# A change to a kernel

A Trainium2 kernel in raw Bass. Each change is traced through the code before it is run; then its result is given, and at the end why.

## The inputs

From the reference program:

~~~python
D_MODEL = 1024
BATCH = 1
SEQ = 1024
DEPTH = 2
PLE_DIM = 256
N_HEADS_DIFF = 4
DIFF_HEAD_DIM = 128
DIFF_HALF = DIFF_HEAD_DIM // 2
N_HEADS_FOX = 4
FOX_HEAD_DIM = 128
DIFF_W = N_HEADS_DIFF * DIFF_HEAD_DIM
FOX_W = N_HEADS_FOX * FOX_HEAD_DIM
MIX_W_EVEN = DIFF_W + FOX_W
EVEN_IN = 3 * DIFF_W + 3 * FOX_W + N_HEADS_FOX
Q_BLOCK = 128
GLA_HEADS = 4
GLA_DK = (D_MODEL // 2) // GLA_HEADS
GLA_DV = D_MODEL // GLA_HEADS
GLA_LOWRANK = 16
GLA_GATE_NORM = 16.0
GLA_CHUNK = 64
MIX_W_ODD = GLA_HEADS * GLA_DV
ODD_IN = 2 * GLA_HEADS * GLA_DK + 2 * GLA_HEADS * GLA_DV + GLA_LOWRANK
D_FF = 4 * D_MODEL
EPS = 1e-6
N_EVEN = (DEPTH + 1) // 2
N_ODD = DEPTH // 2
kernel_name = "hybrid_diff_fox_gla_trunk"
_drawn_inputs = setup_inputs
def setup_inputs(seed: int = 0) -> dict:
    key = jax.random.key(seed)
    ks = jax.random.split(key, 32)
    def nrm(k, shape, scale):
        return jax.random.normal(k, shape, jnp.float32) * scale
    def gain(k, shape):
        return 1.0 + 0.02 * jax.random.normal(k, shape, jnp.float32)
    return {
        "x": nrm(ks[0], (BATCH, SEQ, D_MODEL), 1.0),
        "p": nrm(ks[1], (DEPTH, BATCH, SEQ, PLE_DIM), 1.0),
        "norm_mix": gain(ks[2], (DEPTH, D_MODEL)),
        "norm_mlp": gain(ks[3], (DEPTH, D_MODEL)),
        "norm_ple": gain(ks[4], (DEPTH, D_MODEL)),
        "norm_final": gain(ks[5], (D_MODEL,)),
        "even_w_in": nrm(ks[6], (N_EVEN, D_MODEL, EVEN_IN), D_MODEL ** -0.5),
        "even_b_f": jax.random.uniform(ks[7], (N_EVEN, N_HEADS_FOX), jnp.float32, 1.0, 4.0),
        "lam_q1": nrm(ks[8], (N_EVEN, DIFF_HALF), 0.1),
        "lam_k1": nrm(ks[9], (N_EVEN, DIFF_HALF), 0.1),
        "lam_q2": nrm(ks[10], (N_EVEN, DIFF_HALF), 0.1),
        "lam_k2": nrm(ks[11], (N_EVEN, DIFF_HALF), 0.1),
        "diff_subln": gain(ks[12], (N_EVEN, DIFF_HEAD_DIM)),
        "even_w_o": nrm(ks[13], (N_EVEN, MIX_W_EVEN, D_MODEL), MIX_W_EVEN ** -0.5),
        "odd_w_in": nrm(ks[14], (N_ODD, D_MODEL, ODD_IN), D_MODEL ** -0.5),
        "odd_w_gk": nrm(ks[15], (N_ODD, GLA_LOWRANK, GLA_HEADS * GLA_DK), GLA_LOWRANK ** -0.5),
        "odd_b_gk": nrm(ks[16], (N_ODD, GLA_HEADS * GLA_DK), 0.1),
        "gla_onorm": gain(ks[17], (N_ODD, GLA_DV)),
        "odd_w_o": nrm(ks[18], (N_ODD, MIX_W_ODD, D_MODEL), MIX_W_ODD ** -0.5),
        "w_up": nrm(ks[19], (DEPTH, D_MODEL, D_FF), D_MODEL ** -0.5),
        "w_down": nrm(ks[20], (DEPTH, D_FF, D_MODEL), D_FF ** -0.5),
        "w_ple_gate": nrm(ks[21], (DEPTH, D_MODEL, D_MODEL), D_MODEL ** -0.5),
        "w_ple_proj": nrm(ks[22], (DEPTH, PLE_DIM, D_MODEL), PLE_DIM ** -0.5),
    }
def setup_inputs(seed=0):
    import zlib
    import numpy as np
    out = dict(_drawn_inputs(seed))
    spreads = {}
    factors = {'norm_ple': 49.634,
     'norm_final': 7.282,
     'lam_k1': 8.0,
     'lam_q2': 8.0,
     'diff_subln': 5.114,
     'odd_b_gk': 3.101,
     'gla_onorm': 30.901,
     'norm_mlp': 2.786}
    for name, (base, spread) in spreads.items():
        noise = np.random.default_rng([zlib.crc32(name.encode()), seed]).standard_normal(out[name].shape)
        drawn = base * np.exp(spread * noise) if base else spread * noise
        out[name] = __import__('jax').numpy.asarray(drawn.astype(out[name].dtype))
    for name, factor in factors.items():
        out[name] = (out[name] * factor).astype(out[name].dtype)
    return out
~~~

## The kernel

This version passes the check below. Parts that the changes do not touch are left out, as marked.

~~~python
from contextlib import ExitStack
import concourse.bass as bass
from concourse import mybir
from concourse.alu_op_type import AluOpType as ALU
F32 = mybir.dt.float32
F32R = mybir.dt.float32r
I32 = mybir.dt.int32
ACT = mybir.ActivationFunctionType
AX = mybir.AxisListType.X
ds = bass.ds
P = 128
D = 1024
SEQ = 1024
KT = D // P
HALF = SEQ // 2
# ... lines 16 to 27 left out
DIFF_HEADS = 4
GLA_HEADS = 4
# ... lines 30 to 35 left out
SIG_GATE1 = SIG_MIX1 + 4 * GLA_HEADS
LAM_INIT = 0.8 - 0.6 * 1.0
MASKED = -1.0e30
LOW_ROW = 32
GATE_ROWS = LOW_ROW + DIFF_HEADS
SUB_LAG = DIFF_HEADS
O_ORDER = [0, 1, 2, 4, 5, 6, 3, 7]
# ... lines 43 to 49 stand in the diff
    def __init__(self, counts, units):
        left = KT * units - sum(counts)
        assert left >= 0, left
        self.counts = list(counts[:-1]) + [counts[-1] + left]
        self.units = units
    def complete(self, point):
        return sum(self.counts[:point]) // KT
# ... lines 57 to 66 left out
class Idx:
    def __init__(self, c, terms=()):
        self.c, self.terms = c, tuple(terms)
    def __add__(self, n):
        if isinstance(n, Idx):
            return Idx(self.c + n.c, self.terms + n.terms)
        return Idx(self.c + n, self.terms)
    def times(self, m):
        return Idx(self.c * m, [(k * m, r) for k, r in self.terms])
    def half(self):
        return Idx(self.c // 2, [(k // 2, r) for k, r in self.terms])
    @property
    def parity(self):
        assert all(k % 2 == 0 for k, _ in self.terms)
        return self.c % 2
    def at(self, add=0):
        v = self.c + add
        for k, r in self.terms:
            v = r * k + v
        return v
    def cols(self, n, scale=None, add=0):
        s = self.times(n if scale is None else scale)
        return ds(s.at(add), n)
class Chain:
    def __init__(self, eng, sem):
        self.eng, self.sem, self.base, self.n = eng, sem, Idx(0), 0
    def link(self, ins):
        self.n += 1
        ins.then_inc(self.sem, 1)
        self.eng.wait_ge(self.sem, self.base.at(self.n))
    def enter(self, reg, steps, start=0):
# ... lines 98 to 115 left out
PLAN = [plan_layer(0), plan_layer(1)]
# ... lines 117 to 168 left out
def build_trunk(nc, x_t, p_t, panels, folds, gains, b_f, lam_vec, g_sub, w_gk, b_gk, g_on, out_t):
# ... lines 170 to 173 left out
    with ctx:
# ... lines 175 to 183 left out
        def sb(name, shape, dt=F32):
            return ctx.enter_context(nc.sbuf_tensor(name, shape, dt))
        def sem(name):
            return ctx.enter_context(nc.semaphore(name))
# ... lines 188 to 192 left out
        a_hi, a_lo, p_raw, pp = m["a_hi"], m["a_lo"], m["p_raw"], m["pp"]
# ... lines 194 to 209 left out
        b_hi, b_lo, o_raw, pt_hi, pt_lo = m["b_hi"], m["b_lo"], m["o_raw"], m["pt_hi"], m["pt_lo"]
# ... lines 211 to 224 left out
        wraw = sb("wraw", [P, 2, KT, P])
        whi = sb("whi", [P, 2, KT, P], F32R)
        wlo = sb("wlo", [P, 2, KT, P], F32R)
        rstd = sb("rstd", [P, SEQ])
        m = overlay([("sumsq", [P, 2, HALF], F32)],
                    [("q2_rest", [P, SEQ], F32R)])
        sumsq, q2_rest = m["sumsq"], m["q2_rest"]
        m = overlay([("zt", [P, 2, HALF], F32), ("zs", [P, 2, HALF], F32)],
                    [("cm", [P, SEQ], F32R), ("q1_rest", [P, SEQ], F32R)])
        zt, zs, cm, q1_rest = m["zt"], m["zs"], m["cm"], m["q1_rest"]
        ones = sb("ones", [P, P])
# ... lines 236 to 241 left out
        gcol = sb("gcol", [P, 7 * KT])
# ... lines 243 to 253 left out
        SEL = 36
        EB = 40
        EPSC = 60
        MARK = 50
        gemm_ps = ctx.enter_context(nc.psum_tensor("gemm_ps", [P, 2, HALF], F32))
        s_ps = ctx.enter_context(nc.psum_tensor("s_ps", [P, 2, SEQ], F32))
# ... lines 260 to 268 left out
        w_loaded = [sem("w_loaded0"), sem("w_loaded1")]
        w_hi_ready, w_lo_ready = sem("w_hi_ready"), sem("w_lo_ready")
        unit_ready, unit_free = sem("unit_ready"), sem("unit_free")
        x_hi_ready, x_lo_ready = sem("x_hi_ready"), sem("x_lo_ready")
        sq_ready, sq_added = sem("sq_ready"), sem("sq_added")
        norm_sum, norm_ms, norm_root = sem("norm_sum"), sem("norm_ms"), sem("norm_root")
# ... lines 275 to 293 left out
        h_spilled, p_loaded, out_stored = sem("h_spilled"), sem("p_loaded"), sem("out_stored")
        p_hi_ready, p_lo_ready = sem("p_hi_ready"), sem("p_lo_ready")
        sig_ready, h_ready, o_gated = sem("sig_ready"), sem("h_ready"), sem("o_gated")
        final_ready, final_gp = sem("final_ready"), sem("final_gp")
# ... lines 298 to 358 left out
        def late_part(name, kk):
# ... lines 360 to 364 left out
            if name == "T4" and kk < 2:
                return zt[:, kk]
            return hid_raw[:, {("T2", 3): 0, ("T3", 3): 1, ("T4", 2): 2, ("T4", 3): 0}[name, kk]]
        def piece(o, half):
            return h[:, o, half_cols(half)]
        def taken_at(layer, s, j):
            return BLOCKS * SUBS * layer + TAKEN.index((s, j)) + 1
        def t_made(layer, s, name):
# ... lines 373 to 378 stand in the diff
        def _(sp):
            def load_panel(p):
                if not (isinstance(p.at(), int) and p.at() < 2):
                    sp.wait_ge(w_lo_ready, p.at(-1))
                sp.dma_start(wraw[:, p.parity].rearrange("p k m -> p (k m)"),
                             panels[p.cols(1)].rearrange("a p n -> p (a n)")).then_inc(w_loaded[p.parity], 16)
            def load_panels(first, count):
# ... lines 386 to 388 left out
                with sp.Fori(0, count // 2) as i:
                    for s in range(2):
                        load_panel(Idx(first + s, [(2, i)]))
            for layer, st in enumerate(PLAN):
                if layer == 0:
                    sp.dma_start(h[:, 0, half_cols(1)], x_t[0, :, half_cols(1)]).then_inc(x_loaded[0], 16)
                    load_panel(Idx(0))
                    load_panel(Idx(1))
                    for o in range(2, KT, 2):
                        sp.dma_start(h[:, o], x_t[o]).then_inc(x_loaded[o], 16)
# ... lines 399 to 401 left out
                def wo_and_residual(o, first):
                    if first and layer == 1:
                        sp.wait_ge(gla_o, GLA_HEADS * NQT)
                        sp.wait_ge(h_spilled, 16 * KT)
# ... lines 406 to 408 left out
                    if first and layer == 0:
                        sp.wait_ge(scores_ready, task(Idx(HEADS - 1), NQT - 1, 0, False).at(1))
                    if not (first and layer == 1):
                        residual(o, first)
                def residual(o, first):
                    src = x_t if layer == 0 else h_dram
                    for s in range(2):
                        if not (first and layer == 0):
                            sp.wait_ge(h_loaded[s], (o.half() + 4 * layer).times(16).at())
# ... lines 418 to 420 left out
                if layer == 0:
                    sp.wait_ge(o_evacuated, 4 * HEADS + 1)
                with sp.Fori(1, KT // 2) as i:
                    wo_and_residual(Idx(0, [(2, i)]), False)
                def load_raw(n):
# ... lines 426 to 432 left out
                    first, size = fold_offset(layer, n), P * pieces_of(n)
# ... lines 434 to 437 left out
                def store(n, i, src, count, stored):
                    sp.wait_ge(hid_ready, 4 * (UPS * layer + n) + count)
                    sp.dma_start(hid_dram[n, i], src).then_inc(stored, 16)
                def load_hidden(s, name):
                    if s == 0:
                        sp.wait_ge(up_lo_ready, len(UP_LO) * (layer + 1))
                        sp.wait_ge(up_t3_ready, 4 * (layer + 1))
                    elif name == "B11":
                        sp.wait_ge(hid_lo_ready, taken_at(layer, s - 1, X_BLOCK.index("T2")))
                        sp.wait_ge(t_ready, t_made(layer, s - 1, "T4"))
                    else:
                        last = {"B12": "T3", "B22": "B22", "B21": "T4"}[name]
                        sp.wait_ge(hid_lo_ready, taken_at(layer, s - 1, X_BLOCK.index(last)))
# ... lines 451 to 453 left out
                    sp.wait_ge(stored, 16 * (number + 1))
                    sp.dma_start(hid_raw[:, B_RAW[name]], hid_dram[s, B_RAW[name]]).then_inc(raw_loaded[name], 16)
# ... lines 456 to 472 left out
                for n in range(UPS, TURNS):
                    s = n - UPS + 2
                    if n + 2 < TURNS:
                        load_raw(n + 2)
                    if s < SUBS:
                        for name in ("B11", "B12", "B22", "B21"):
# ... lines 479 to 493 stand in the diff
                nc.tensor.matmul(out, hi_w, hi_x, start=start, stop=False, skip_group_check=True)
                nc.tensor.matmul(out, hi_w, lo_x, start=False, stop=False, skip_group_check=True)
                return nc.tensor.matmul(out, lo_w, hi_x, start=False, stop=stop, skip_group_check=True)
            def norm_sums(n, out=s_ps[:, 0]):
                for half in range(2):
                    pe.wait_ge(sq_added, 16 * n + 15 + half)
                    nc.tensor.matmul(out[:, half_cols(half)], ones[:], sumsq[:, half], start=True,
                                     stop=True).then_inc(norm_sum, 1)
            def unit(p, half, hi, lo, x_base=None, k_order=range(KT), places=range(KT), half_major=False):
                s, u = p.parity, p.times(2) + half
                if 0 in places:
                    if half == 0:
                        pe.wait_ge(w_lo_ready, p.at(1))
                    if not (isinstance(u.at(), int) and u.at() < 2):
                        pe.wait_ge(unit_free, u.at(-1))
# ... lines 509 to 514 left out
                if KT - 1 in places:
                    last.then_inc(unit_ready, 1)
# ... lines 517 to 529 left out
            def stage(p, count, hi, lo, x_base=None, norm=None, k_order=range(KT), begun=0, half_major=False):
                if x_base is not None:
                    for s in range(2):
                        first = s == 0
                        panel(p + s, hi, lo, x_base if first else None, norm if first else None,
                              k_order if first else range(KT), begun if first else 0, half_major)
                    p, count = p + 2, count - 2
                with pe.Fori(0, count // 2) as i:
                    for s in range(2):
                        panel(p + Idx(s, [(2, i)]), hi, lo)
            def attention(hd, diff, share):
# ... lines 541 to 548 left out
                def scores(i, mp):
# ... lines 550 to 552 left out
                    for c0 in range(0, keys, HALF):
# ... lines 554 to 557 left out
                        if diff:
                            k_both = k_pair[mp][:, c0:c1]
                            nc.tensor.matmul(out, q_twice[mp][:, qs], k_both, start=True, stop=False,
                                             skip_group_check=True)
                            nc.tensor.matmul(out, q_rest[mp][:, qs], k_both, start=False, stop=False,
                                             skip_group_check=True)
# ... lines 564 to 702 left out
            def rest_of_layer(layer):
# ... lines 704 to 717 left out
                def fold_turn(n):
                    t, count = turn_of(layer, n), pieces_of(n)
                    down = n >= UPS
                    for j, (_, _, name, start) in enumerate(FOLD):
                        out = BANKS[n % 2][name]
                        pe.wait_ge(blk_lo_ready, BLOCKS * t + j + 1)
                        if j == 0 and n == 1:
                            pe.wait_ge(unit_free, 2 * st["gate"])
                            pe.wait_ge(norm_ms, 2 * (st["norm"] + 1) + 2)
# ... lines 727 to 751 left out
                for j in range(4):
                    p = st["ple"] + j
                    s = p % 2
                    pe.wait_ge(w_lo_ready, p + 1)
# ... lines 756 to 760 left out
                    for e in range(2):
                        if j:
                            pe.wait_ge(unit_free, 2 * p + e - 1)
                        for b in range(2):
                            for k in range(2):
                                o = k * HALF + (2 * e + b) * P
                                last = product(s_ps[:, 1 - e, half_cols(b)], wh[:, o:o + P], wl[:, o:o + P],
                                               a_hi[:, 4 + k, half_cols(half)], a_hi[:, 6 + k, half_cols(half)],
# ... lines 769 to 775 stand in the diff
                if k == KT - 1:
                    norm_sums(st["norm"])
                for p in range(2):
                    if k == 0:
                        pe.wait_ge(w_lo_ready, p + 1)
                    for half in range(2):
                        pe.wait_ge(x_lo_ready, 2 * k + half + 1)
                        out = gemm_ps[:, half] if p == 0 else to_ps[:, half_cols(half)]
                        last = product(out, whi[:, p, k], wlo[:, p, k], a_hi[:, k, half_cols(half)],
                                       a_lo[:, k, half_cols(half)], k == 0, k == KT - 1)
                        if k == KT - 1:
                            last.then_inc(unit_ready, 1)
            pe.wait_ge(ph_ready, 1)
            for n, out in enumerate((s_ps[:, 1], gemm_ps[:].rearrange("p h n -> p (h n)"))):
                p = st["heads"] + 1 + n
                pe.wait_ge(w_lo_ready, p + 1)
                if n:
                    pe.wait_ge(unit_free, 2)
                for half in range(2):
                    for k in range(KT):
                        last = product(out[:, half_cols(half)], whi[:, p % 2, k], wlo[:, p % 2, k],
                                       a_hi[:, k, half_cols(half)], a_lo[:, k, half_cols(half)], k == 0, k == KT - 1)
                    last.then_inc(unit_ready, 1)
# ... lines 799 to 803 left out
            st = PLAN[1]
            panel(Idx(st["mix"]), a_hi, a_lo, Idx(st["x_mix"]), st["norm"])
            gk_sums(Idx(0))
            p = Idx(st["heads"])
            for j in range(4):
                panel(p + j, a_hi, a_lo)
            gla_head(Idx(0), GLA_SHARE[8], p + 4, p + 1, True)
            with pe.Fori(1, GLA_HEADS - 1) as i:
                hd = Idx(0, [(1, i)])
                gla_head(hd, GLA_SHARE[12], hd.times(6) + (st["heads"] + 2), hd.times(6) + (st["heads"] - 1), True)
# ... lines 814 to 820 stand in the diff
            gp.dma_start(gcol[:], gains).then_inc(gains_loaded, 16)
            gp.dma_start(colc[:, GSUB:GSUB + 1], g_sub).then_inc(const_loaded, 16)
            gp.dma_start(colc[0:GATE_ROWS, BF:BF + 1], b_f).then_inc(const_loaded, 16)
            gp.dma_start(colc[:, BGK:BGK + GLA_HEADS], b_gk).then_inc(const_loaded, 16)
            gp.dma_start(colc[:, GON:GON + 2], g_on).then_inc(const_loaded, 16)
            gp.dma_start(wgk_all[:], w_gk).then_inc(const_loaded, 16)
            gp.dma_start(lam_in, lam_vec.rearrange("a n -> (a n)").partition_broadcast(P)).then_inc(const_loaded, 16)
            steps.link(nc.gpsimd.memset(ident[:], 0.0))
            steps.link(nc.gpsimd.affine_select(out=ident[:], in_=ident[:], compare_op=ALU.not_equal, fill=1.0,
                                               base=0, pattern=[[-1, P]], channel_multiplier=1))
            steps.link(nc.gpsimd.memset(colc[:, SEL:SEL + DIFF_HEADS], 0.0))
            for row in (0, LOW_ROW):
                sel = colc[:, SEL:SEL + DIFF_HEADS]
                steps.link(nc.gpsimd.affine_select(out=sel, in_=sel, compare_op=ALU.not_equal, fill=1.0, base=-row,
                                                   pattern=[[-1, DIFF_HEADS]], channel_multiplier=1))
            steps.link(nc.gpsimd.memset(mask_f, 0.0))
            nc.gpsimd.affine_select(out=mask_f, in_=mask_f, compare_op=ALU.is_ge, fill=MASKED,
                                    base=0, pattern=[[-1, P]], channel_multiplier=1).then_inc(gp_const, 1)
            def add_squares(n, o, half):
                a = o.times(2) + (16 * n + half)
                gp.wait_ge(sq_ready, a.at(1))
                return a
            def tile_squares(n, o, first):
                for half in range(2):
                    a = add_squares(n, o, half)
                    if first:
                        if n >= 1:
                            gp.wait_ge(norm_sum, 2 * n)
                        nc.gpsimd.tensor_copy(sumsq[:, half], zs[:, half]).then_inc(sq_added, 1)
                    else:
                        gp.wait_ge(sq_added, a.at(-1))
                        nc.gpsimd.tensor_tensor(sumsq[:, half], sumsq[:, half], zs[:, half],
                                                ALU.add).then_inc(sq_added, 1)
            def all_squares(n, after=None):
                tile_squares(n, Idx(0), True)
                if after:
                    after(Idx(0))
                with gp.Fori(1, KT) as o:
                    tile_squares(n, Idx(0, [(1, o)]), False)
                    if after:
                        after(Idx(0, [(1, o)]))
# ... lines 862 to 876 left out
            for layer, st in enumerate(PLAN):
# ... lines 878 to 929 left out
                def t3_lo(kk):
                    gp.wait_ge(up_hi_ready, len(UP_ORDER) * layer + UP_ORDER.index((4, kk)) + 1)
                    hi, lo = up_block(4, kk)
                    nc.gpsimd.tensor_tensor(lo, late_part("T3", kk), hi, ALU.subtract).then_inc(up_t3_ready, 1)
# ... lines 934 to 953 left out
                for n in range(TURNS):
# ... lines 955 to 971 left out
                    if n == LAST - 1:
                        for o in range(2):
                            tile_squares(st["norm"] + 2, Idx(o), o == 0)
                for o in range(2, KT):
                    tile_squares(st["norm"] + 2, Idx(o), False)
                def spill(o):
# ... lines 978 to 991 stand in the diff
            A = nc.scalar.activation
            eps = colc[:, EPSC:EPSC + 1]
            def w_hi(p):
                if p.at() is not None and isinstance(p.at(), int) and p.at() >= PANELS:
                    return
                act.wait_ge(w_loaded[p.parity], p.half().times(16).at(16))
                if not (isinstance(p.at(), int) and p.at() < 2):
                    act.wait_ge(unit_ready, p.times(2).at(-2))
                A(whi[:, p.parity], wraw[:, p.parity], ACT.Copy).then_inc(w_hi_ready, 1)
            def finish(n, o, half, next_hi):
                a = o.times(2) + (16 * n + half)
                src = h[:, o.cols(1), half_cols(half)].rearrange("p a n -> p (a n)")
                if not (isinstance(a.at(), int) and a.at() < 2):
                    act.wait_ge(sq_added, a.at(-1))
                if next_hi is not None:
                    A(next_hi[:, o.cols(1), half_cols(half)].rearrange("p a n -> p (a n)"), src, ACT.Copy,
                      scale=gcol[:, o.cols(1, add=KT * n)]).then_inc(x_hi_ready, 1)
                A(zs[:, half], src, ACT.Square).then_inc(sq_ready, 1)
            def ln_exp_tables():
                nc.scalar.preload_act_table_set("natural_log_exp_and_others")
            def norm_root_of(n, src=s_ps[:, 0]):
                for half in range(2):
                    act.wait_ge(norm_sum, 2 * n + half + 1)
                    r = rstd[:, half_cols(half)]
                    A(r, src[:, half_cols(half)], ACT.Ln, scale=1.0 / D, bias=eps).then_inc(norm_ms, 1)
                    act.wait_ge(norm_ms, 2 * n + half + 1)
                    A(r, r, ACT.Exp, scale=-0.5).then_inc(norm_root, 1)
# ... lines 1019 to 1025 left out
            def split_k(hd, mp):
                act.wait_ge(unit_free, hd.times(6).at(6))
                own = map_rows(mp)
                A(k_pair[mp][own], k_raw[own], ACT.Copy)
            def split_q(mp):
                own = map_rows(mp)
                A(q_twice[mp][own], q_raw[own], ACT.Copy).then_inc(qk_hi_ready, 1)
            def second_q(mp):
                own, other = map_rows(mp), map_rows(1 - mp)
                A(q_twice[mp][other], q_raw[own], ACT.Copy).then_inc(q_second_ready, 1)
# ... lines 1036 to 1045 left out
            def split_gates(hd):
                A(cm[0:GATE_ROWS], c_row[0:GATE_ROWS], ACT.Copy,
                  scale=colc[0:GATE_ROWS, hd.cols(1, add=SEL - DIFF_HEADS)]).then_inc(cm_hi_ready, 1)
# ... lines 1049 to 1181 left out
            def rest_of_layer(layer):
# ... lines 1183 to 1256 left out
                def next_hi(o, half):
# ... lines 1258 to 1265 left out
                    A(b_hi[:, o, half_cols(half)], piece(o, half), ACT.Copy,
                      scale=g(st["norm"] + 2, o)).then_inc(x_hi_ready, 1)
# ... lines 1268 to 1298 left out
                for n in range(TURNS):
                    for j in range(BLOCKS):
# ... lines 1301 to 1324 left out
                        if n == LAST and j == 4:
                            act.wait_ge(fold_done, BLOCKS * turn_of(layer, LAST) + 3)
                            w_hi(Idx(st["gate"]))
# ... lines 1328 to 1331 left out
                w_hi(Idx(st["gate"] + 1))
                act.wait_ge(p_loaded, 16 * (layer + 1))
                A(a_hi[:, 4:6], p_raw[:], ACT.Copy).then_inc(p_hi_ready, 1)
                for o in range(KT):
                    for half in range(2):
                        tail_square(o, half)
                norm_root_of(st["norm"] + 2, to_ps)
                def sigmoid(p, o, half):
                    act.wait_ge(unit_free, p.times(2).at(half + 1))
                    act.wait_ge(sq_added, (o.times(2) + (16 * (st["norm"] + 3) + half)).at(-1))
                    A(zs[:, half], zt[:, half], ACT.Sigmoid).then_inc(sig_ready, 1)
# ... lines 1343 to 1354 stand in the diff
                for j in range(1, 5):
# ... lines 1356 to 1369 stand in the diff
            ln_exp_tables()
            w_hi(Idx(0))
            act.wait_ge(gains_loaded, 16)
            for o in range(KT):
                for half in range(2):
                    act.wait_ge(x_first if (o, half) == (0, 0) else x_loaded[o], 16)
                    finish(0, Idx(o), half, a_hi)
                if o == 0:
                    w_hi(Idx(1))
            act.wait_ge(gp_const, 1)
            A(ident_r[:], ident[:], ACT.Copy)
            A(mask_r[:], mask_f, ACT.Copy)
            act.wait_ge(const_ready, 1)
            A(negones_r[:], ones[:], ACT.Copy, scale=-1.0).then_inc(ph_ready, 1)
            w_hi(Idx(2))
            norm_root_of(0)
            act.wait_ge(const_ready, 2)
            A(colc[:, LAM1:LAM1 + 2], colc[:, LAM1:LAM1 + 2], ACT.Exp).then_inc(lam_exp, 1)
# ... lines 1388 to 1406 left out
            with act.Fori(1, GLA_HEADS - 1) as i:
# ... lines 1408 to 1413 left out
            act.wait_ge(unit_ready, 2 * st["wo"])
            for half in range(2):
                for o in range(KT):
                    if half == 0 and o == KT - 2:
                        output_gate(Idx(st["heads"] + 23), (1,))
                    if o == KT - 1:
                        act.wait_ge(o_gated, half + 1)
                    split_o(o_raw1, Idx(o), (half,))
# ... lines 1422 to 1427 stand in the diff
            V = nc.vector
            def w_lo(p):
                if isinstance(p.at(), int) and p.at() >= PANELS:
                    return
                dve.wait_ge(w_hi_ready, p.at(1))
                V.tensor_tensor(wlo[:, p.parity], wraw[:, p.parity], whi[:, p.parity],
                                ALU.subtract).then_inc(w_lo_ready, 1)
            def tile_of(t, o, half):
                return t[:, o.cols(1), half_cols(half)].rearrange("p a n -> p (a n)")
            def split_lo(n, o, half, x, hi, lo):
                dve.wait_ge(x_hi_ready, x.at(1))
                V.scalar_tensor_tensor(tile_of(lo, o, half), tile_of(h, o, half), gcol[:, o.cols(1, add=KT * n)],
                                       tile_of(hi, o, half), ALU.mult, ALU.subtract).then_inc(x_lo_ready, 1)
            def norm_scale(n):
                dve.wait_ge(norm_root, 2 * n + 2)
            def bank(half, rows=P):
                return gemm_ps[0:rows, half]
            def evacuate_raw(hd, u, src=None, weights=True):
# ... lines 1446 to 1448 left out
                dve.wait_ge(unit_ready, p.times(2).at(half + 1))
                dst = (q_raw, k_raw, v_t)[u // 2][:, half_cols(half)]
                if u < 2:
                    V.scalar_tensor_tensor(dst, src, colc[:, hd.cols(1, add=QS)],
                                           rstd[:, half_cols(half)], ALU.mult, ALU.mult).then_inc(unit_free, 1)
                else:
                    V.tensor_tensor(dst, src, rstd[:, half_cols(half)], ALU.mult).then_inc(unit_free, 1)
# ... lines 1456 to 1461 left out
            def q_rest_of(mp):
                own = map_rows(mp)
                V.tensor_tensor(q_rest[mp][own], q_raw[own], q_twice[mp][own],
                                ALU.subtract).then_inc(qk_lo_ready, 1)
# ... lines 1466 to 1617 left out
            def last_gates(p):
# ... lines 1619 to 1625 left out
                def gate(half):
                    dve.wait_ge(sig_ready, SIG_GATE1 - 2 + half + 1)
                    steps.link(V.tensor_tensor(zt[:, half], zt[:, half], zs[:, half], ALU.mult))
                    o = o_raw1[:, KT - 1, half_cols(half)]
                    V.scalar_tensor_tensor(o, o, colc[:, GON + 1:GON + 2], zt[:, half], ALU.mult,
                                           ALU.mult).then_inc(o_gated, 1)
                    dve.wait_ge(o_gated, half + 1)
# ... lines 1633 to 1644 left out
            def gla_head(hd, share, first, following):
# ... lines 1646 to 1701 left out
                V.tensor_tensor(dec[:].rearrange("p (c n) -> p c n", n=P),
                                b[:, :, P - 1:P].to_broadcast([P, NQT, P]), b, ALU.subtract).then_inc(dec_in, 1)
# ... lines 1704 to 1706 left out
                for c in range(NQT):
# ... lines 1708 to 1717 left out
                    V.tensor_copy(o_raw1[:, hd.times(2).cols(2, scale=1), c * P:(c + 1) * P],
                                  s_ps[:, c % 2, 0:DV].rearrange("p (t n) -> p t n", n=P)).then_inc(gla_o_free, 1)
# ... lines 1720 to 1729 left out
                steps.link(last)
                take(len(share.counts))
            def pairs(count, body, links=0):
                with dve.Fori(0, count // 2) as i:
                    steps.enter(i, links)
# ... lines 1735 to 1740 stand in the diff
                    return gcol[:, KT * n + o:KT * n + o + 1]
                def t_part(name, kk):
                    n, e, o = st["norm"] + 1, 2 * kk, 2 * kk + 1
                    done = 16 * layer
                    first, minus, col = {"T1": (piece(e, 1), G_PART, g(n, e)),
# ... lines 1746 to 1754 left out
                    V.scalar_tensor_tensor(late_part(name, kk), first, col, minus, ALU.mult,
                                           ALU.subtract).then_inc(up_t_ready, 1)
                def up_lo(j, kk):
                    name, (hi, lo) = X_BLOCK[j], up_block(j, kk)
                    dve.wait_ge(up_hi_ready, len(UP_ORDER) * layer + UP_ORDER.index((j, kk)) + 1)
                    if name in B_RAW:
                        o, half = 2 * kk + (name != "B11"), int(name == "B22")
                        V.scalar_tensor_tensor(lo, piece(o, half), g(st["norm"] + 1, o), hi, ALU.mult,
                                               ALU.subtract).then_inc(up_lo_ready, 1)
                    else:
                        V.tensor_tensor(lo, late_part(name, kk), hi, ALU.subtract).then_inc(up_lo_ready, 1)
                def w_blk_lo(n, j):
                    dve.wait_ge(blk_hi_ready, BLOCKS * turn_of(layer, n) + j + 1)
                    V.tensor_tensor(flat(blk(wlo, layer, n, j)), w_src(n, j), flat(blk(whi, layer, n, j)),
                                    ALU.subtract).then_inc(blk_lo_ready, 1)
# ... lines 1770 to 1773 left out
                def up_out(n, j):
# ... lines 1775 to 1778 left out
                    if j == 2:
                        dve.wait_ge(c11_stored, 16 * up)
                        if n == 0:
                            dve.wait_ge(norm_root, 2 * (st["norm"] + 1) + 2)
                        V.scalar_tensor_tensor(C11, b["A"], 0.0, rstd[:, half_cols(0)], ALU.max,
                                               ALU.mult).then_inc(fold_read, 1)
# ... lines 1785 to 1795 left out
                        V.tensor_tensor(C12[n % 2], b["D"], C12[n % 2], ALU.add).then_inc(fold_read, 1)
# ... lines 1797 to 1815 left out
                            V.tensor_copy(u2, b["A"]).then_inc(fold_read, 1)
                        else:
                            V.tensor_tensor(u2, b["A"], u2, ALU.add).then_inc(fold_read, 1)
# ... lines 1819 to 1834 left out
                        V.tensor_tensor(out, b["A" if j == 2 else "E" if j == 6 else "D"], out, ALU.add).then_inc(fold_read, 1)
# ... lines 1836 to 1918 left out
                w_lo(Idx(st["gate"] + 1))
                n = st["norm"] + 3
                dve.wait_ge(p_hi_ready, layer + 1)
                V.tensor_tensor(a_hi[:, 6:8], p_raw[:], a_hi[:, 4:6], ALU.subtract).then_inc(p_lo_ready, 1)
                norm_scale(n - 1)
                def gate_in(p, half):
                    dve.wait_ge(unit_ready, p.times(2).at(half + 1))
                    V.tensor_tensor(zt[:, half], bank(half), rstd[:, half_cols(half)], ALU.mult).then_inc(unit_free, 1)
                def gate_out(o, half):
                    g = o.times(2) + half
                    dve.wait_ge(sig_ready, g.at((0 if layer == 0 else SIG_GATE1) + 1))
                    steps.link(V.tensor_tensor(zt[:, half], zs[:, half], tile_of(pp, o, half), ALU.mult))
                    V.tensor_tensor(tile_of(h, o, half), tile_of(h, o, half), zt[:, half], ALU.add).then_inc(h_ready, 1)
# ... lines 1932 to 1938 stand in the diff
                        if half == 0:
                            next_lo(o + (-1), 1)
# ... lines 1941 to 1947 stand in the diff
                for j in range(4):
                    for e in range(2):
                        o = 4 * (j % 2) + 2 * e
                        dve.wait_ge(unit_ready, 2 * (st["ple"] + j) + e + 1)
                        V.tensor_copy(pp[:, o:o + 2, half_cols(j // 2)],
                                      s_ps[:, 1 - e].rearrange("p (a n) -> p a n", n=HALF)).then_inc(unit_free, 1)
                    w_lo(Idx(st["ple"] + j + 2))
                for half in range(2):
# ... lines 1956 to 1961 stand in the diff
                    for s in range(2):
                        gate(Idx(s, [(2, i)]))
                    steps.leave(KT // 2 - 2, 4)
                for o in (KT - 2, KT - 1):
                    gate(Idx(o))
                next_lo(Idx(KT - 1), 1)
            V.memset(ones[:], 1.0).then_inc(const_ready, 1)
# ... lines 1969 to 1971 left out
            steps.link(V.memset(colc[:, ONE:ONE + 1], 1.0))
            dve.wait_ge(gains_loaded, 16)
            w_lo(Idx(0))
            for o in range(KT):
                for half in range(2):
                    split_lo(0, Idx(o), half, Idx(2 * o + half), a_hi, a_lo)
                    dve.wait_ge(sq_ready, 2 * o + half + 1)
                    if o == 0:
                        V.tensor_copy(sumsq[:, half], zs[:, half]).then_inc(sq_added, 1)
                    else:
                        dve.wait_ge(sq_added, 2 * o + half - 1)
                        V.tensor_tensor(sumsq[:, half], sumsq[:, half], zs[:, half], ALU.add).then_inc(sq_added, 1)
# ... lines 1984 to 1997 left out
            for half in range(2):
                dve.wait_ge(unit_ready, half + 1)
                V.tensor_tensor(prob[0:F, 0, half_cols(half)], bank(half, F), rstd[0:F, half_cols(half)],
                                ALU.mult).then_inc(unit_free, 1)
            for u in range(2):
                evacuate_raw(Idx(0), u, to_ps[:, half_cols(u)])
            dve.wait_ge(unit_free, 2)
# ... lines 2005 to 2030 left out
            for half in range(2):
                dve.wait_ge(unit_ready, 2 * st["mix"] + half + 1)
                V.tensor_tensor(gl_t[0:LOWRANK, half_cols(half)], bank(half, LOWRANK), rstd[0:LOWRANK, half_cols(half)],
                                ALU.mult).then_inc(unit_free, 1)
# ... lines 2035 to 2037 left out
            steps.link(V.memset(resets[:], 1.0))
            steps.link(V.memset(resets[:, 0:SEQ:P], 0.0))
# ... lines 2040 to 2047 left out
            with dve.Fori(1, GLA_HEADS - 1) as i:
                hd = Idx(0, [(1, i)])
                links = 2 + 1 + 1 + 1 + 8
                steps.enter(i, links, 1)
                gla_head(hd, GLA_SHARE[12], hd.times(6) + (st["heads"] + 2), True)
                steps.leave(GLA_HEADS - 2, links)
# ... lines 2054 to 2065 stand in the diff
    from concourse.bass_utils import run_bass_kernel_spmd
    a = {k: np.asarray(v) for k, v in inputs.items()}
    def panel(w):
        k, n = w.shape
        return w.reshape(k // P, P, n // P, P).transpose(2, 1, 0, 3).reshape(n // P, P, -1)
    def padded(w):
# ... lines 2072 to 2079 left out
    def layer_tail(w_o, i):
        parts = [panel(w_o)]
        proj = a["w_ple_proj"][i].reshape(2, P, 2, HALF).transpose(2, 1, 0, 3).reshape(2, P, -1)
        gate = panel(a["w_ple_gate"][i])
# ... lines 2084 to 2096 left out
    def gate(hd):
        g = 4 * W + hd * DV
        return [cols(odd, g), cols(odd, g + P)]
# ... lines 2100 to 2120 left out
    args.append(nc.dram_tensor("out_t", [KT, P, SEQ], F32, kind="ExternalOutput").ap())
# ... lines 2122 to 2125 left out
~~~

## The check

Each version is built for the chip and then run in the instruction-level simulator with its race detector on. The run must end, and the outputs must be finite and agree with the reference within bounds. A version can fail by a data race, a semaphore race, a deadlock, NaN or inf, wrong values, a read of memory that it has not written, or a refusal by the build. The simulator fills memory that was never written with NaN and refuses most reads of bytes that still belong to an earlier tile. The race detector takes semaphore waits and drains, with what follows from them, as order. Queue order serves between TensorE's matmuls and transposes, except in the row-tile case below; on another engine it does not order a compute instruction's write after an earlier compute instruction's read, whatever the distance. It also counts as data races, when nothing orders them, two engines on one PSUM bank and 32-partition quadrant, reads included; two matmuls from different row tiles of one tiling mode into one bank and quadrant; and two Pool instructions in which different Q7 cores both read or both write the same 16 partitions, the cores being counted from each operand's start partition. A wait on an engine's compute instruction covers its earlier compute instructions. Most reads of SBUF or PSUM bytes last written under another tensor's name are refused, padding included.

## Change 1, to the kernel above

~~~diff
--- before.py
+++ after.py
@@ -43,7 +43,14 @@
 PANELS_MIX = 1 + 3 * HEADS
 PANELS_LAYER = PANELS_MIX + KT + 4 + KT
 PANELS = 2 * PANELS_LAYER
-FINAL_GP = 2
+LATE = 4
+GROUPS_LATE = [(0, HALF), (HALF, HALF // 2), (HALF + HALF // 2, HALF // 2)]
+LATE_UNITS = LATE * len(GROUPS_LATE)
+FIRST_LATE = PANELS - LATE
+LATE_SQUARES = 16 * 6 + 2 * (KT - LATE)
+SCALED = {7: (0, 1), 8: (2, 3), 9: (4, 5), 10: (6, 7)}
+def late_tile(k):
+    return (KT - LATE + k % LATE,) + GROUPS_LATE[k // LATE]
 GROUPS = [1 if i < 4 else 2 for i in range(NQT)]
 GROUPS_HEAD = sum(GROUPS)
 class Share:
@@ -373,6 +380,12 @@
             return 4 * (SUBS * layer + s) + T_COUNT[name]
         def turned(i, g, diff):
             return s_ps[:, i % 2, HALF:SEQ] if g and not diff else to_ps[:, 0:HALF]
+        def late_hi(k):
+            return a_hi[:, k]
+        def late_lo(k):
+            return a_hi[:, LATE + k]
+        def group_cols(t, n):
+            return t.rearrange("p h n -> p (h n)")[:, GROUPS_LATE[n][0]:sum(GROUPS_LATE[n])]
         def half_cols(half):
             return slice(half * HALF, (half + 1) * HALF)
         @block.sync
@@ -479,15 +492,12 @@
                             load_hidden(s, name)
                 sp.wait_ge(blk_lo_ready, BLOCKS * turn_of(layer, LAST))
                 load_panels(st["gate"], 4 + KT)
-            for half in range(2):
+            for n, (c, size) in enumerate(GROUPS_LATE):
                 for o in range(0, KT, 2):
-                    if o < KT - FINAL_GP:
-                        sp.wait_ge(final_ready, (KT - FINAL_GP) * half + o + 2)
-                    else:
-                        sp.wait_ge(final_gp, FINAL_GP * half + o - (KT - FINAL_GP) + 2)
-                    sp.dma_start(out_t[o:o + 2, :, half_cols(half)].rearrange("a p n -> p a n"),
-                                 h[:, o:o + 2, half_cols(half)]).then_inc(out_stored, 16)
-            sp.wait_ge(out_stored, 16 * KT)
+                    sp.wait_ge(final_ready, KT * n + o + 2)
+                    sp.dma_start(out_t[o:o + 2, :, c:c + size].rearrange("a p n -> p a n"),
+                                 h[:, o:o + 2, c:c + size]).then_inc(out_stored, 16)
+            sp.wait_ge(out_stored, 16 * KT // 2 * len(GROUPS_LATE))
         @block.tensor
         def _(pe):
             def product(out, hi_w, lo_w, hi_x, lo_x, start, stop):
@@ -769,7 +779,7 @@
                                                k == 0, k == 1)
                         last.then_inc(unit_ready, 1)
                 panel(Idx(st["gate"] + 5), b_hi, b_lo)
-                stage(Idx(st["gate"] + 6), KT - 2, b_hi, b_lo)
+                stage(Idx(st["gate"] + 6), KT - 2 - (LATE if layer else 0), b_hi, b_lo)
             st = PLAN[0]
             pe.wait_ge(const_ready, 1)
             for k in range(KT):
@@ -814,7 +824,30 @@
             gla_head(Idx(3), GLA_SHARE[6], Idx(st["heads"] + 20), Idx(st["heads"] + 17), False)
             panel(Idx(st["heads"] + 23), a_hi, a_lo)
             rest_of_layer(1)
-            norm_sums(6)
+            def late_sums(n):
+                last = n == len(GROUPS_LATE) - 1
+                c, size = GROUPS_LATE[n]
+                out = s_ps[:, 0, c:c + size]
+                pe.wait_ge(sq_added, LATE_SQUARES + LATE * (n + 1) - last)
+                ins = nc.tensor.matmul(out, ones[:], group_cols(sumsq[:], n), start=True, stop=not last,
+                                       skip_group_check=True)
+                if last:
+                    pe.wait_ge(sq_ready, LATE_SQUARES + LATE_UNITS)
+                    ins = nc.tensor.matmul(out, ones[:], zs[:, (LATE_UNITS - 1) % 2, 0:size], start=False, stop=True,
+                                           skip_group_check=True)
+                ins.then_inc(norm_sum, 1)
+            for k in range(LATE_UNITS):
+                _, c, size = late_tile(k)
+                pe.wait_ge(w_lo_ready, FIRST_LATE + k % LATE + 1)
+                pe.wait_ge(unit_free, 2 * FIRST_LATE + k - 1)
+                for kk in range(KT):
+                    w = slice(kk * P, (kk + 1) * P)
+                    last = product(gemm_ps[:, k % 2, 0:size], late_hi(k % LATE)[:, w], late_lo(k % LATE)[:, w],
+                                   b_hi[:, kk, c:c + size], b_lo[:, kk, c:c + size], kk == 0, kk == KT - 1)
+                last.then_inc(unit_ready, 1)
+                if k % LATE == 1 and k > LATE:
+                    late_sums(k // LATE - 1)
+            late_sums(len(GROUPS_LATE) - 1)
         @block.gpsimd
         def _(gp):
             steps = Chain(gp, g_step)
@@ -978,14 +1011,16 @@
                     gp.wait_ge(h_ready, o.times(2).at(2))
                     gp.dma_start(h_dram[o.cols(1)].rearrange("a p n -> p (a n)"),
                                  h[:, o.cols(1)].rearrange("p a n -> p (a n)")).then_inc(h_spilled, 16)
-                all_squares(st["norm"] + 3, spill if layer == 0 else None)
-            for half in range(2):
-                gp.wait_ge(norm_root, 2 * 6 + half + 1)
-                for o in range(KT - FINAL_GP, KT):
-                    out = h[:, o, half_cols(half)]
-                    steps.link(nc.gpsimd.tensor_tensor(out, out, rstd[:, half_cols(half)], ALU.mult))
-                    nc.gpsimd.tensor_scalar(out, out, gcol[:, 6 * KT + o:6 * KT + o + 1], None,
-                                            ALU.mult).then_inc(final_gp, 1)
+                if layer == 0:
+                    all_squares(st["norm"] + 3, spill)
+            for o in range(KT - LATE):
+                tile_squares(6, Idx(o), o == 0)
+            for k in range(LATE_UNITS - 1):
+                n, size = k // LATE, late_tile(k)[2]
+                gp.wait_ge(sq_ready, LATE_SQUARES + k + 1)
+                gp.wait_ge(sq_added, LATE_SQUARES + k)
+                out = group_cols(sumsq[:], n)
+                nc.gpsimd.tensor_tensor(out, out, zs[:, k % 2, 0:size], ALU.add).then_inc(sq_added, 1)
         @block.scalar
         def _(act):
             steps = Chain(act, a_step)
@@ -1343,12 +1378,13 @@
                 def finish_gated(o, half):
                     act.wait_ge(h_ready, o.times(2).at(16 * layer + half + 1))
                     finish(st["norm"] + 3, o, half, a_hi if layer == 0 else None)
-                def gate(o):
+                def gate(o, weights=True):
                     p = o + (st["gate"] + 4)
                     for half in range(2):
                         sigmoid(p, o, half)
                         finish_gated(o, half)
-                    w_hi(p + 2)
+                    if weights:
+                        w_hi(p + 2)
                 w_hi(Idx(st["gate"] + 2))
                 for half in range(2):
                     sigmoid(Idx(st["gate"]), Idx(0), half)
@@ -1356,14 +1392,44 @@
                     w_hi(Idx(st["gate"] + 2 + j))
                 for half in range(2):
                     finish_gated(Idx(0), half)
-                gate(Idx(1))
-                with act.Fori(1, KT // 2 - 1) as i:
-                    for s in range(2):
-                        gate(Idx(s, [(2, i)]))
-                for o in (KT - 2, KT - 1):
-                    gate(Idx(o))
-                ln_exp_tables()
-                norm_root_of(st["norm"] + 3)
+                if layer == 0:
+                    gate(Idx(1))
+                    with act.Fori(1, KT // 2 - 1) as i:
+                        for s in range(2):
+                            gate(Idx(s, [(2, i)]))
+                    for o in (KT - 2, KT - 1):
+                        gate(Idx(o))
+                    ln_exp_tables()
+                    norm_root_of(st["norm"] + 3)
+                else:
+                    for o in range(1, KT - LATE):
+                        gate(Idx(o), o == 1)
+                        if o > 1:
+                            late_w_hi(o - 2)
+            def late_w_hi(k):
+                n = FIRST_LATE + k
+                act.wait_ge(w_loaded[n % 2], 16 * (n // 2 + 1))
+                act.wait_ge(unit_ready, 2 * (PLAN[1]["ple"] + 4))
+                A(late_hi(k), wraw[:, n % 2].rearrange("p k m -> p (k m)"), ACT.Copy).then_inc(w_hi_ready, 1)
+            def late_gates():
+                for k in range(LATE_UNITS):
+                    o, c, size = late_tile(k)
+                    act.wait_ge(unit_free, 2 * FIRST_LATE + k + 1)
+                    act.wait_ge(sq_added, LATE_SQUARES + k - 1)
+                    A(zs[:, k % 2, 0:size], zt[:, k % 2, 0:size], ACT.Sigmoid).then_inc(sig_ready, 1)
+                    if k + 2 < LATE:
+                        late_w_hi(k + 2)
+                    act.wait_ge(h_ready, 16 + 2 * (KT - LATE) + k + 1)
+                    A(zs[:, k % 2, 0:size], h[:, o, c:c + size], ACT.Square).then_inc(sq_ready, 1)
+                    if k == LATE + 2 or k == LATE_UNITS - 1:
+                        ln_exp_tables()
+                        for n in (0,) if k == LATE + 2 else range(1, len(GROUPS_LATE)):
+                            c, size = GROUPS_LATE[n]
+                            r = rstd[:, c:c + size]
+                            act.wait_ge(norm_sum, 2 * 6 + n + 1)
+                            A(r, s_ps[:, 0, c:c + size], ACT.Ln, scale=1.0 / D, bias=eps).then_inc(norm_ms, 1)
+                            act.wait_ge(norm_ms, 2 * 6 + n + 1)
+                            A(r, r, ACT.Exp, scale=-0.5).then_inc(norm_root, 1)
             act.dma_start(h[:, 0, half_cols(0)], x_t[0, :, half_cols(0)]).then_inc(x_first, 16)
             for o in range(1, KT, 2):
                 act.dma_start(h[:, o], x_t[o]).then_inc(x_loaded[o], 16)
@@ -1422,6 +1488,7 @@
                 if half == 0:
                     w_hi(Idx(st["heads"] + 25))
             rest_of_layer(1)
+            late_gates()
         @block.vector
         def _(dve):
             steps = Chain(dve, v_step)
@@ -1735,6 +1802,11 @@
                     for s in range(2):
                         body(Idx(s, [(2, i)]))
                     steps.leave(count // 2, links)
+            def late_w_lo(k):
+                n = FIRST_LATE + k
+                dve.wait_ge(w_hi_ready, n + 1)
+                V.tensor_tensor(late_lo(k), wraw[:, n % 2].rearrange("p k m -> p (k m)"), late_hi(k),
+                                ALU.subtract).then_inc(w_lo_ready, 1)
             def rest_of_layer(layer):
                 st = PLAN[layer]
                 def g(n, o):
@@ -1932,7 +2004,7 @@
                 def next_lo(o, half):
                     if layer == 0:
                         split_lo(n, o, half, o.times(2) + (PLAN[1]["x_mix"] + half), a_hi, a_lo)
-                def gate(o):
+                def gate(o, weights=True):
                     p = o + (st["gate"] + 4)
                     for half in range(2):
                         gate_in(p, half)
@@ -1941,7 +2013,8 @@
                         else:
                             next_lo(o, 0)
                         gate_out(o, half)
-                    w_lo(p + 2)
+                    if weights:
+                        w_lo(p + 2)
                 for half in range(2):
                     gate_in(Idx(st["gate"]), half)
                 w_lo(Idx(st["gate"] + 2))
@@ -1956,6 +2029,12 @@
                     gate_out(Idx(0), half)
                     if half == 1:
                         next_lo(Idx(0), 0)
+                if layer == 1:
+                    for o in range(1, KT - LATE):
+                        gate(Idx(o), o == 1)
+                        if o > 1:
+                            late_w_lo(o - 2)
+                    return
                 gate(Idx(1))
                 with dve.Fori(1, KT // 2 - 1) as i:
                     steps.enter(i, 4, 1)
@@ -2054,12 +2133,26 @@
             gla_head(Idx(3), GLA_SHARE[6], p + 20, False)
             last_gates(p + 23)
             rest_of_layer(1)
-            for half in range(2):
-                dve.wait_ge(norm_root, 2 * 6 + half + 1)
-                for o in range(KT - FINAL_GP):
-                    out = h[:, o, half_cols(half)]
-                    V.scalar_tensor_tensor(out, out, gcol[:, 6 * KT + o:6 * KT + o + 1], rstd[:, half_cols(half)],
+            def final(n, tiles):
+                c, size = GROUPS_LATE[n]
+                dve.wait_ge(norm_root, 2 * 6 + n + 1)
+                for o in tiles:
+                    out = h[:, o, c:c + size]
+                    V.scalar_tensor_tensor(out, out, gcol[:, 6 * KT + o:6 * KT + o + 1], rstd[:, c:c + size],
                                            ALU.mult, ALU.mult).then_inc(final_ready, 1)
+            for k in range(LATE_UNITS):
+                o, c, size = late_tile(k)
+                z, out = zt[:, k % 2, 0:size], h[:, o, c:c + size]
+                dve.wait_ge(unit_ready, 2 * FIRST_LATE + k + 1)
+                V.tensor_tensor(z, gemm_ps[:, k % 2, 0:size], rstd[:, c:c + size], ALU.mult).then_inc(unit_free, 1)
+                if k + 2 < LATE:
+                    late_w_lo(k + 2)
+                dve.wait_ge(sig_ready, SIG_GATE1 + 2 * (KT - LATE) + k + 1)
+                steps.link(V.tensor_tensor(z, zs[:, k % 2, 0:size], pp[:, o, c:c + size], ALU.mult))
+                V.tensor_tensor(out, out, z, ALU.add).then_inc(h_ready, 1)
+                final(0, SCALED.get(k, ()))
+            for n in range(1, len(GROUPS_LATE)):
+                final(n, range(KT))
 def kernel(**inputs):
     import numpy as np
     import concourse.bacc as bacc
~~~

### Trace

1. The diff, hunk by hunk.
   - Constants: LATE=4, column groups (0,512), (512,256), (768,256), LATE_UNITS=12, FIRST_LATE=PANELS-4 (call it F), LATE_SQUARES=96+8=104, and SCALED.
   - Helpers: `late_hi(k)`=a_hi[:,k], `late_lo(k)`=a_hi[:,4+k], and `group_cols` over flattened sumsq or similar.
   - sync: output DMAs in 3 groups, with waits on final_ready; `final_gp` is unused now.
   - tensor: the last stage shrinks by 4 panels in layer 1. The `norm_sums(6)` call is replaced by 12 late units in gemm_ps and by `late_sums` in s_ps[:,0].
   - gpsimd: squares for o=0..3, then 11 late adds into sumsq. The final scaling is removed.
   - scalar: `gate` gets a weights flag, the layer-1 branch changes, and `late_w_hi` and `late_gates` are added.
   - vector: `late_w_lo`, the layer-1 gates, and a late loop with `final`.

2. Panel numbering. `st["ple"]` follows the gate panel, so output tile o≥1 uses panel gate+4+o, and o=4 is gate+8 = PANELS-4 = F. In layer 1 the PE runs gate+5 plus a stage of 8-2-4=2 panels, gate+6 and gate+7. Late panels therefore start at F with 2F earlier units. The counts agree.

3. Weight splits. DVE `gate(Idx(1), True)` issues `w_lo(gate+7)`, which brings w_lo_ready to F. `late_w_lo(0)` after o=2 gives F+1, and `late_w_lo(1)` after o=3 gives F+2. Inside the late loop k=0 and k=1 give F+3 and F+4. PE waits `FIRST_LATE + k % LATE + 1`, so the two match. The raw load of panel F+2 waits w_lo_ready ≥ F+1, which `late_w_lo(0)` supplies. w_loaded at 16*(n//2+1) equals the older formula.

4. Are a_hi tiles 0..7 free when the late weights land there? Tiles 4..7 hold the PLE operands. `act.wait_ge(unit_ready, 2 * (PLAN[1]["ple"] + 4))` covers all PLE units, and `late_w_lo` follows through w_hi_ready. Both halves are written under the name a_hi before PE reads them. That part holds on the printed lines.

5. Can the engines block one another? DVE k=0 frees its unit (unit_free 2F+1) and then waits for w_hi_ready F+3. ACT runs sigmoid 0 after unit_free 2F+1, then `late_w_hi(2)`, and only then waits for h_ready 25. DVE proceeds to sig_ready and the add. At k=6 ACT waits for norm_sum 13, which PE raises in `late_sums(0)` after unit 5. That needs sq_added 108, meaning the adds k=0..3. DVE at k=7 waits for norm_root 13, which ACT raises at the end of its k=6. No cycle appears.

6. Late gemm banks. PE unit k waits unit_free ≥ 2F+k-1, meaning unit k-2 was evacuated. For k=0, 2F-1 covers the previous user of bank 0; for k=11 it covers unit 9. The banks alternate correctly.

7. zt reuse on DVE. Does the write of zt[:,k%2] at k follow the add's read at k-2? DVE at k-1 waited for sigmoid k-1. ACT issued that sigmoid only after waiting for h_ready of add k-2. Queue order is not needed here.

8. zs reuse. Sigmoid k waits sq_added 104+k-1, meaning square k-2 was added: k=0 gives 103, k=11 gives 114. Square k overwrites after h_ready, which follows the DVE product through `steps.link`. Square 11 is never added by Pool; PE reads zs[:,1,0:256] itself after sq_ready 116. Nothing writes that slot afterwards.

9. sumsq. Pool's k runs 0..10, waiting sq_added 104+k each time, and ends at 115. `late_sums` waits for 108, 112 and 115. `tile_squares(6, 0, first)` waits norm_sum 12, so the older sums are finished. Each add works inside its own group of columns.

10. s_ps[:,0] is where `late_sums` writes. A row is 1024 fp32, or 4096 bytes, which is two 2 KiB banks. Group 0 fills the first bank. Group 1 (columns 512..767) and group 2 (768..1023) both lie in the second. The start flag of group 2 clears only written bits, and group 1 is complete by then, so the values survive. Does ACT's read of group 1 exclude PE's write of group 2?
    - PE calls `late_sums(0)` after unit 5, `late_sums(1)` after unit 9, and `late_sums(2)` after unit 11; norm_sum becomes 13, 14, 15.
    - ACT at k=11 loops n in (1, 2). For n=1 it waits `2 * 6 + n + 1` = 14, then reads s_ps[:,0,512:768] with Ln.
    - PE's group 2: the first matmul waits sq_added 115, from Pool's add of square 10. The second waits sq_ready 116, from ACT's Square 11. Both write columns 768..1023.

11. Looking for an edge in either direction. For Ln(1) to follow the group 2 matmuls ACT would need norm_sum 15, and it has only 14 at that point. For the matmuls to follow Ln(1), PE would need norm_ms or norm_root after it. PE waits only for sq_added and sq_ready, and Square 11 precedes Ln(1) on ACT. Therefore Square 11 releases both the second matmul on PE and, in queue order, the Ln on ACT. The first matmul is equally free of the Ln. Both accesses cover all 128 partitions. The Trainium skill's PSUM page says two engines on one bank and quadrant collide even at disjoint columns, with no arbitration by the chip. The pair is unordered whatever the timing.

12. Does the same happen with group 0? ACT's Ln(0) at k=6 reads the first bank, while PE next touches s_ps in the second bank at `late_sums(1)`. The banks differ, so that is clean. The older `norm_sums` used one bank per half and never shared one.

13. rstd and the final scaling. ACT overwrites rstd[:,0:512] at k=6, after h_ready of late unit 6; DVE last read group 0 at k=3. The other groups change after k=11's h_ready. `final` waits norm_root 13, 14, 15 before reading rstd and h. Group 0's tiles 0..7 are scaled at k=7..10, so final_ready reaches 8, 16, 24 and sync's waits `KT * n + o + 2` match. out_stored is 16*8//2*3=192 for 12 DMAs.

14. Weighing. The counters, weight slots and scratch reuse close. The shared second bank of s_ps[:,0] does not: PE's group 2 sums and ACT's Ln of group 1 are unordered on every schedule. The values would probably be right and the run would finish, so the forecast is a reported PSUM bank race.

Verdict before the run: it fails with a data race (chance of passing: 4 in 100).

### Result

The version deadlocked.

~~~text
DeadlockException: Deadlock detected!
simulate(): machine quiescent with 5 timeline(s) still parked — deadlock:
  Core 0: ACT waits for DVE, DVE waits for ACT.
  The program has branches, so an instruction said to be still to come may never run.
  Core 0: ACT is stuck at I-19482 (EventSemaphore, just before kernel.py:1419): unit_free (Sem105) is 173 and must be >= 174. DVE I-24990 (TensorTensor, kernel.py:2147) would add 1, but comes 1 instruction after I-24989, where DVE is stuck; 10 more instructions would add to it.
  Core 0: DVE is stuck at I-24989 (EventSemaphore, just before kernel.py:2147): norm_root (Sem112) is 12 and must be >= 13. ACT I-19518 (Activation, kernel.py:1432) would add 1, but comes 22 instructions after I-19482, where ACT is stuck; 2 more instructions would add to it.
  Core 0: PL is stuck at I-15198 (EventSemaphore, just before kernel.py:1023): sq_ready (Sem108) is 105 and must be >= 106. ACT I-19488 (Activation, kernel.py:1423) would add 1, but comes 4 instructions after I-19482, where ACT is stuck; 10 more instructions would add to it.
  Core 0: SP is stuck at I-1187 (DMACopy, kernel.py:498): final_ready (Sem170) is 0 and must be >= 2. DVE I-25040 (TensorScalarPtr, kernel.py:2141) would add 1, but comes 29 instructions after I-24989, where DVE is stuck; 23 more instructions would add to it.
  Core 0: PE is stuck at I-13434 (EventSemaphore, just before kernel.py:504): w_lo_ready (Sem103) is 89 and must be >= 90. DVE I-24992 (TensorTensor, kernel.py:1808) would add 1, but comes 2 instructions after I-24989, where DVE is stuck.
~~~

## Trying a fix

DVE parks at norm_root 12, needing 13, and ACT at unit_free 173, needing 174. With F = 86, 173 means that only late unit 0 was evacuated. The line `final(0, SCALED.get(k, ()))` runs at every k, and `final` waits for norm_root 13 even when its tiles are empty. DVE therefore waits at k=0, while ACT raises 13 only at k=6, after sigmoids that need later evacuations. Step 5 placed this wait at k=7. PE, PL and SP starve behind these two. The call has to be made only for the keys of `SCALED`. Steps 10 and 11 rightly found a second fault: ACT's Ln of group 1 shares a bank with PE's group 2 sums. ACT has to wait for norm_sum 15 there, which needs no new semaphore.

~~~diff
--- before.py
+++ after.py
@@ -1427,5 +1427,5 @@
                             c, size = GROUPS_LATE[n]
                             r = rstd[:, c:c + size]
-                            act.wait_ge(norm_sum, 2 * 6 + n + 1)
+                            act.wait_ge(norm_sum, 2 * 6 + (len(GROUPS_LATE) if n else 1))
                             A(r, s_ps[:, 0, c:c + size], ACT.Ln, scale=1.0 / D, bias=eps).then_inc(norm_ms, 1)
                             act.wait_ge(norm_ms, 2 * 6 + n + 1)
@@ -2151,5 +2151,6 @@
                 steps.link(V.tensor_tensor(z, zs[:, k % 2, 0:size], pp[:, o, c:c + size], ALU.mult))
                 V.tensor_tensor(out, out, z, ALU.add).then_inc(h_ready, 1)
-                final(0, SCALED.get(k, ()))
+                if k in SCALED:
+                    final(0, SCALED[k])
             for n in range(1, len(GROUPS_LATE)):
                 final(n, range(KT))
~~~

DVE now reaches k=7 before it needs norm_root 13, and ACT can raise that at k=6 from sums made after unit 5. At k=11 ACT waits for norm_sum 15, whose inputs are Pool's add 10 and the Square already issued, so no cycle forms. Both accesses to the second bank are then ordered. The remaining risk is an overlap among left-out tensor layouts, or another fault in the late units that the deadlock hid; the printed counters close. Chance of passing: 86 in 100.

The patched version passed the check.

The run confirms that both engines get past late unit 0 and that the patched version, not run on a chip, ends with outputs in bounds. Guarding the `final` call cures the deadlock without dropping any scaling. The `norm_sum` hunk was not tested alone; by the code it orders the shared bank, and gives up the overlap of group 1's `Ln` with the group 2 sums.

## Why change 1 failed

The deciding rule is in the code: a wait issued by a Python call stands whether or not its loop has trips. Before the change DVE took these waits once per half, after all its gates, with tiles to scale. A chip would hang too (not run), since the only increment to 13 lies behind the cycle; the Trainium skill's page on debugging hangs names unsatisfiable semaphore waits as a cause.

The trace in hindsight. Step 5 went wrong. It says "DVE at k=7 waits for norm_root 13" and "No cycle appears", assuming that `final` does nothing when `SCALED` has no entry for k. Step 13 places the scaling rightly at k=7..10, but does not ask where `final` waits when it has no tiles. Writing out the first DVE trip would have shown it: `SCALED.get(0, ())` is `()`, yet `dve.wait_ge` comes before `for o in tiles`.

Step 14 then ranked the bank conflict first. Its "the run would finish" is false for the same reason as step 5. Its "The values would probably be right" need not hold for a chip, where by the PSUM page colliding reads mostly return wrong data. The finding of steps 10 and 11 is sound by the printed lines and the PSUM page, but the failing run stopped before it and does not show it. The patched version does not have it: ACT reads group 1 only once `norm_sum` is 15, after the last matmul into that bank. The counts in steps 9 and 13 and the banks in step 12 hold.

To carry over. When a helper that waits before its loop is called on every trip with a possibly empty list, run the first empty call by hand and find which trip of the other engine raises the awaited value.
